# SSD decay rows moved from PE broadcasts to a DRAM round trip, PE warm-up matmuls, gpsimd share of the weight split, and re-homed scratch tiles

A Trainium2 kernel in Tile, reviewed for correctness before it was run.

## The reference

~~~python
import jax, jax.numpy as jnp
from jax import lax
import numpy as np
D_MODEL = 1024
BATCH = 1
SEQ = 512
DEPTH = 1
PLE_DIM = 256
EPS = 1e-6
SSD_HEADDIM = 64
SSD_INNER = D_MODEL
SSD_HEADS = SSD_INNER // SSD_HEADDIM
SSD_GROUPS = 2
SSD_STATE = 128
SSD_CONV = 4
SSD_CHUNK = 128
SSD_CONV_CH = SSD_INNER + 2 * SSD_GROUPS * SSD_STATE
CONF_CH = D_MODEL
CONF_KERNEL = 31
OFF_XBC = SSD_INNER
OFF_DT = OFF_XBC + SSD_CONV_CH
OFF_GLU = OFF_DT + SSD_HEADS
OFF_GATE = OFF_GLU + 2 * CONF_CH
N_IN = OFF_GATE + 2 * D_MODEL
N_GROUPS = 4
EXPERTS_PER_GROUP = 8
N_EXPERTS = N_GROUPS * EXPERTS_PER_GROUP
TOP_K = 2
D_EXPERT = 512
MOE_BLOCK = 256
kernel_name = 'hybrid_ssd_conformer_hmoe_block'
def rms_norm(x, g):
    xf = x.astype(jnp.float32)
    y = xf * lax.rsqrt(jnp.mean(xf * xf, axis=-1, keepdims=True) + EPS)
    return (y * g.astype(jnp.float32)).astype(x.dtype)
def layer_norm(x, g, b):
    xf = x.astype(jnp.float32)
    mu = jnp.mean(xf, axis=-1, keepdims=True)
    xc = xf - mu
    y = xc * lax.rsqrt(jnp.mean(xc * xc, axis=-1, keepdims=True) + EPS)
    return (y * g.astype(jnp.float32) + b.astype(jnp.float32)).astype(x.dtype)
def causal_dwconv(x, w, b):
    k, c = w.shape
    y = lax.conv_general_dilated(
        x, w[:, None, :].astype(x.dtype), window_strides=(1,), padding=((k - 1, 0),),
        dimension_numbers=('NWC', 'WIO', 'NWC'), feature_group_count=c)
    return y + b.astype(x.dtype)
def ssd_chunked(x, dt, a, b_mat, c_mat):
    bsz, seq, h, p = x.shape
    g, n = b_mat.shape[2], b_mat.shape[3]
    r = h // g
    q = SSD_CHUNK
    nc = seq // q
    xdt = (x * dt[..., None]).reshape(bsz, nc, q, g, r, p)
    a_cs = jnp.cumsum((dt * a).reshape(bsz, nc, q, g, r), axis=2)
    bc = b_mat.reshape(bsz, nc, q, g, n)
    cc = c_mat.reshape(bsz, nc, q, g, n)
    causal = jnp.tril(jnp.ones((q, q), dtype=bool))[None, None, :, :, None, None]
    seg = a_cs[:, :, :, None] - a_cs[:, :, None, :]
    decay = jnp.exp(jnp.where(causal, seg, -jnp.inf))
    cb = jnp.einsum('bclgn,bcsgn->bclsg', cc, bc)
    y_diag = jnp.einsum('bclsgr,bcsgrp->bclgrp', cb[..., None] * decay, xdt)
    decay_end = jnp.exp(a_cs[:, :, -1:] - a_cs)
    states = jnp.einsum('bcsgn,bcsgrp->bcgrpn', bc, xdt * decay_end[..., None])
    chunk_decay = jnp.exp(a_cs[:, :, -1])
    def step(carry, inp):
        st, dec = inp
        return carry * dec[..., None, None] + st, carry
    init = jnp.zeros((bsz, g, r, p, n), jnp.float32)
    _, prev = lax.scan(step, init, (jnp.moveaxis(states, 1, 0), jnp.moveaxis(chunk_decay, 1, 0)))
    prev = jnp.moveaxis(prev, 0, 1)
    y_off = jnp.einsum('bclgn,bcgrpn->bclgrp', cc, prev) * jnp.exp(a_cs)[..., None]
    return (y_diag + y_off).reshape(bsz, seq, h, p)
def ssd_branch(proj, conv_w, conv_b, dt_bias, a_log, d_skip, norm_g, w_out):
    bsz, seq, _ = proj.shape
    z = proj[..., :SSD_INNER]
    xbc = jax.nn.silu(causal_dwconv(proj[..., OFF_XBC:OFF_DT], conv_w, conv_b))
    dt_raw = proj[..., OFF_DT:OFF_GLU]
    gn = SSD_GROUPS * SSD_STATE
    xs = xbc[..., :SSD_INNER].astype(jnp.float32).reshape(bsz, seq, SSD_HEADS, SSD_HEADDIM)
    bm = xbc[..., SSD_INNER:SSD_INNER + gn].astype(jnp.float32).reshape(bsz, seq, SSD_GROUPS, SSD_STATE)
    cm = xbc[..., SSD_INNER + gn:].astype(jnp.float32).reshape(bsz, seq, SSD_GROUPS, SSD_STATE)
    dt = jax.nn.softplus(dt_raw.astype(jnp.float32) + dt_bias.astype(jnp.float32))
    a = -jnp.exp(a_log.astype(jnp.float32))
    y = ssd_chunked(xs, dt, a, bm, cm) + d_skip.astype(jnp.float32)[:, None] * xs
    y = y.reshape(bsz, seq, SSD_INNER).astype(proj.dtype)
    y = rms_norm(y * jax.nn.silu(z), norm_g)
    return y @ w_out
def conformer_branch(proj, dw_w, dw_b, ln_g, ln_b, w_out):
    glu = proj[..., OFF_GLU:OFF_GLU + CONF_CH] * jax.nn.sigmoid(proj[..., OFF_GLU + CONF_CH:OFF_GATE])
    c = causal_dwconv(glu, dw_w, dw_b)
    c = jax.nn.silu(layer_norm(c, ln_g, ln_b))
    return c @ w_out
def hier_moe(u, wg, bg, we, be, w_gate, w_up, w_down):
    n, d = u.shape
    g_logits = (u @ wg).astype(jnp.float32) + bg.astype(jnp.float32)
    g_idx = jnp.argmax(g_logits, axis=-1)
    g_prob = jnp.take_along_axis(jax.nn.softmax(g_logits, axis=-1), g_idx[:, None], axis=-1)
    e_logits = ((u @ we).astype(jnp.float32) + be.astype(jnp.float32)).reshape(n, N_GROUPS, EXPERTS_PER_GROUP)
    e_in = jnp.take_along_axis(e_logits, g_idx[:, None, None], axis=1)[:, 0]
    top_v, top_i = lax.top_k(e_in, TOP_K)
    gate_w = jax.nn.softmax(top_v, axis=-1) * g_prob
    expert = g_idx[:, None] * EXPERTS_PER_GROUP + top_i
    n_assign = n * TOP_K
    flat_e = expert.reshape(n_assign)
    order = jnp.argsort(flat_e)
    sorted_e = flat_e[order]
    sorted_tok = order // TOP_K
    sorted_w = gate_w.reshape(n_assign)[order].astype(u.dtype)
    counts = jnp.bincount(flat_e, length=N_EXPERTS)
    padded = (counts + MOE_BLOCK - 1) // MOE_BLOCK * MOE_BLOCK
    pad_end = jnp.cumsum(padded)
    pad_start = pad_end - padded
    start = jnp.cumsum(counts) - counts
    dest = pad_start[sorted_e] + jnp.arange(n_assign) - start[sorted_e]
    n_blocks = -(-n_assign // MOE_BLOCK) + N_EXPERTS
    rows = n_blocks * MOE_BLOCK
    buf = jnp.zeros((rows, d), u.dtype).at[dest].set(u[sorted_tok])
    blk_e = jnp.minimum(jnp.searchsorted(pad_end, jnp.arange(n_blocks) * MOE_BLOCK, side='right'), N_EXPERTS - 1)
    def expert_block(args):
        xb, e = args
        hdn = jax.nn.silu(xb @ w_gate[e]) * (xb @ w_up[e])
        return hdn @ w_down[e]
    yb = lax.map(expert_block, (buf.reshape(n_blocks, MOE_BLOCK, d), blk_e)).reshape(rows, d)
    contrib = yb[dest] * sorted_w[:, None]
    return jnp.zeros((n, d), u.dtype).at[sorted_tok].add(contrib)
def setup_inputs(seed: int = 0) -> dict:
    key = jax.random.key(seed)
    ks = iter(jax.random.split(key, 40))
    f32 = jnp.float32
    def nrm(shape, scale):
        return jax.random.normal(next(ks), shape, f32) * scale
    L = DEPTH
    dt0 = jnp.exp(jax.random.uniform(next(ks), (L, SSD_HEADS), f32, np.log(1e-3), np.log(1e-1)))
    dt_bias = dt0 + jnp.log(-jnp.expm1(-dt0))
    a_log = jnp.log(jax.random.uniform(next(ks), (L, SSD_HEADS), f32, 1.0, 16.0))
    return {
        'x': nrm((BATCH, SEQ, D_MODEL), 1.0),
        'p': nrm((DEPTH, BATCH, SEQ, PLE_DIM), 1.0),
        'norm_mix_g': 1.0 + nrm((L, D_MODEL), 0.01),
        'w_in': nrm((L, D_MODEL, N_IN), D_MODEL ** -0.5),
        'ssd_conv_w': nrm((L, SSD_CONV, SSD_CONV_CH), SSD_CONV ** -0.5),
        'ssd_conv_b': nrm((L, SSD_CONV_CH), 0.01),
        'ssd_dt_bias': dt_bias,
        'ssd_a_log': a_log,
        'ssd_d': 1.0 + nrm((L, SSD_HEADS), 0.1),
        'ssd_norm_g': 1.0 + nrm((L, SSD_INNER), 0.01),
        'w_ssd_out': nrm((L, SSD_INNER, D_MODEL), SSD_INNER ** -0.5),
        'conf_dw_w': nrm((L, CONF_KERNEL, CONF_CH), CONF_KERNEL ** -0.5),
        'conf_dw_b': nrm((L, CONF_CH), 0.01),
        'conf_ln_g': 1.0 + nrm((L, CONF_CH), 0.01),
        'conf_ln_b': nrm((L, CONF_CH), 0.01),
        'w_conf_out': nrm((L, CONF_CH, D_MODEL), CONF_CH ** -0.5),
        'w_o': nrm((L, D_MODEL, D_MODEL), D_MODEL ** -0.5),
        'norm_ffn_g': 1.0 + nrm((L, D_MODEL), 0.01),
        'router_group_w': nrm((L, D_MODEL, N_GROUPS), D_MODEL ** -0.5),
        'router_group_b': nrm((L, N_GROUPS), 0.01),
        'router_expert_w': nrm((L, D_MODEL, N_EXPERTS), D_MODEL ** -0.5),
        'router_expert_b': nrm((L, N_EXPERTS), 0.01),
        'expert_w_gate': nrm((L, N_EXPERTS, D_MODEL, D_EXPERT), D_MODEL ** -0.5),
        'expert_w_up': nrm((L, N_EXPERTS, D_MODEL, D_EXPERT), D_MODEL ** -0.5),
        'expert_w_down': nrm((L, N_EXPERTS, D_EXPERT, D_MODEL), D_EXPERT ** -0.5),
        'norm_ple_g': 1.0 + nrm((L, D_MODEL), 0.01),
        'w_ple_gate': nrm((L, D_MODEL, D_MODEL), D_MODEL ** -0.5),
        'w_ple_proj': nrm((L, PLE_DIM, D_MODEL), PLE_DIM ** -0.5),
        'final_norm_g': 1.0 + nrm((D_MODEL,), 0.01),
    }
def reference(x, p, norm_mix_g, w_in, ssd_conv_w, ssd_conv_b, ssd_dt_bias, ssd_a_log, ssd_d,
              ssd_norm_g, w_ssd_out, conf_dw_w, conf_dw_b, conf_ln_g, conf_ln_b, w_conf_out, w_o,
              norm_ffn_g, router_group_w, router_group_b, router_expert_w, router_expert_b,
              expert_w_gate, expert_w_up, expert_w_down, norm_ple_g, w_ple_gate, w_ple_proj,
              final_norm_g):
    bsz, seq, d = x.shape
    h = x
    for i in range(DEPTH):
        u = rms_norm(h, norm_mix_g[i])
        proj = u @ w_in[i]
        y_ssd = ssd_branch(proj, ssd_conv_w[i], ssd_conv_b[i], ssd_dt_bias[i], ssd_a_log[i],
                           ssd_d[i], ssd_norm_g[i], w_ssd_out[i])
        y_conv = conformer_branch(proj, conf_dw_w[i], conf_dw_b[i], conf_ln_g[i], conf_ln_b[i],
                                  w_conf_out[i])
        gate_ssd = jax.nn.sigmoid(proj[..., OFF_GATE:OFF_GATE + D_MODEL])
        gate_conv = jax.nn.sigmoid(proj[..., OFF_GATE + D_MODEL:])
        h = h + (gate_ssd * y_ssd + gate_conv * y_conv) @ w_o[i]
        u = rms_norm(h, norm_ffn_g[i]).reshape(bsz * seq, d)
        moe = hier_moe(u, router_group_w[i], router_group_b[i], router_expert_w[i],
                       router_expert_b[i], expert_w_gate[i], expert_w_up[i], expert_w_down[i])
        h = h + moe.reshape(bsz, seq, d)
        ple_gate = jax.nn.sigmoid(rms_norm(h, norm_ple_g[i]) @ w_ple_gate[i])
        h = h + (p[i] @ w_ple_proj[i]) * ple_gate
    return rms_norm(h, final_norm_g)
_drawn_inputs = setup_inputs
def setup_inputs(seed=0):
    import zlib
    import numpy as np
    out = dict(_drawn_inputs(seed))
    spreads = {}
    factors = {'norm_mix_g': 2.981,
     'ssd_conv_b': 5.369,
     'ssd_norm_g': 5.177,
     'conf_dw_b': 3.952,
     'conf_ln_g': 6.966,
     'conf_ln_b': 6.421,
     'norm_ffn_g': 3.064,
     'router_group_b': 4.126,
     'router_expert_b': 5.467,
     'norm_ple_g': 64.0,
     'final_norm_g': 30.124,
     'ssd_d': 8.0}
    for name, (base, spread) in spreads.items():
        noise = np.random.default_rng([zlib.crc32(name.encode()), seed]).standard_normal(out[name].shape)
        drawn = base * np.exp(spread * noise) if base else spread * noise
        out[name] = __import__('jax').numpy.asarray(drawn.astype(out[name].dtype))
    for name, factor in factors.items():
        out[name] = (out[name] * factor).astype(out[name].dtype)
    return out
~~~

## The kernel before

This version passed the check below.

Parts that the change does not touch are left out, as marked.

~~~python
from collections import defaultdict
import math
from contextlib import ExitStack
import concourse.bass as bass
import concourse.tile as tile
from concourse import mybir
from concourse._compat import with_exitstack
F32 = mybir.dt.float32
F32R = mybir.dt.float32r
BF = mybir.dt.bfloat16
I32 = mybir.dt.int32
AF = mybir.ActivationFunctionType
OP = mybir.AluOpType
AX = mybir.AxisListType
D = 1024
T = 512
NT = T // 128
KD = D // 128
EPS = 1e-6
INNER = 1024
NH = 16
HD = 64
CONV_CH = 1536
OFF_XBC = INNER
OFF_DT = OFF_XBC + CONV_CH
OFF_GLU = OFF_DT + NH
OFF_GATE = OFF_GLU + 2 * D
NEXP = 32
NGRP = 4
PER = 8
DE = 512
SL = 64
ST = 32
QS = 4 * ST
PLE = 256
CK = 31
_CH = {}
# ... lines 38 to 42 left out
NCHAN = _o
NFIX = 4
PLAN = ["22 22", "22 211", "31 211", "22 211", "31 211", "22 211", "211"]
GROUPS = []
CAP = []
for _g in PLAN:
    GROUPS.append([])
    for _t in _g.split():
        _q = []
        for _n in map(int, _t):
            _q.append((len(CAP), sum(m[2] for m in _q), _n))
            CAP.append(ST * _n)
        assert sum(m[2] for m in _q) == 4
        GROUPS[-1].append(_q)
assert len(CAP) == NEXP
RANK = [0] * NEXP
for _i, _b in enumerate(sorted(range(NEXP), key=lambda b: (b >= NFIX, -CAP[b], b))):
    RANK[_b] = _i
_CST = {}
PAGES = 11
BT = dict(room=8, raw=20, hi=1, page=1.27, mm=3.5, cap=5.0, sp=5, fill=[1.8, 0.9], late=[7, 2])
TUNE = dict(
    seq="x3 u0 x11 u2 x9 x2 x1 u4 x8 x5 x0 x4 u1 x10 x7 x6 u3 ssd z0 z3 z2 z1 u6 u5 u7 g0 g1 g2 c1 c0 c3 g6 "
        "g5 g3 o2 c2 g4 c4 o4 o6 g7 o3 o1 c7 ln o5 o0 c5 o7 c6",
    dt=[1.0, 1.5, 1.5, 6.0, 6.5], stride=3.5, lag=7.0, lead=-4.5, first=0, cb=-2.0, skip=4.0, decay=[0.0, 1.0,
    2.5, 3.5], mix=[1.0, 1.5, 2.5, 3.5], diag=[2.5, 2.5, 4.0, 4.5], sum=[6.0, 5.0], off=[3.5, 6.5], state=[4.5,
    3.5], add=[7.0, 6.5], carry=[6.0, 8.5], gate=7.0, sq=7.5, scale=8.0, norm=[9.5, 9.5], ln1=[0.0, 1.0, 0.0,
    0.0, 1.5, 0.5, 1.0, 2.5], lna=[1.0, 2.0, 1.0, 1.5, 2.0, 2.5, 1.5, 2.5], ln2=2.5, lnr=3.0, ln3=[3.5, 3.5,
    4.5, 5.0, 5.5, 5.5, 5.5, 6.0])
_o = 0
for _n, _w in (("slot", 2 * SL), ("desc", PER), ("sel", NEXP), ("rank", 2 * NEXP), ("addv", NEXP),
               ("eid", 1), ("cap", NEXP), ("cap0", NEXP), ("i2", SL)):
    _CST[_n] = (_o, _w)
    _o += _w
NCST = _o
class Parts:
    def __init__(self, tiles, n):
# ... lines 80 to 84 left out
class Timed:
# ... lines 86 to 89 left out
    def __getattr__(self, name):
        f = getattr(self.eng, name)
        def call(*a, **k):
            o = k["out"] if "out" in k else a[0] if a else None
            if o is not None and hasattr(o, "shape"):
                n = 1
                for v in o.shape[1:]:
# ... lines 97 to 100 left out
class Core:
    def __init__(self, nc):
# ... lines 103 to 105 left out
        self.vector = Timed(nc.vector, self.dve, lambda n, f: n / 960 + (0.13 if f == "scalar_tensor_tensor" else 0.07))
        self.tensor = Timed(nc.tensor, self.pe, lambda n, f: max(0.107, n / 2350))
    def __getattr__(self, name):
        return getattr(self.nc, name)
@with_exitstack
def tile_hybrid(ctx: ExitStack, tc: tile.TileContext, x, p, chan, rowv, rows, cst, w_in, w_ssd, w_conf, w_o,
                rw, eg, eu, ed, w_pg, w_pp, out, dbg=None):
    nc = Core(tc.nc)
    sb = ctx.enter_context(tc.tile_pool(name="sb", bufs=1))
    ps = ctx.enter_context(tc.tile_pool(name="ps", bufs=1, space=bass.MemoryType.PSUM))
    dr = ctx.enter_context(tc.tile_pool(name="dr", bufs=1, space=bass.MemoryType.DRAM))
    ctx.enter_context(tc.manual_schedule())
    def st(shape, dt, tag, bufs=1):
        return sb.tile(shape, dt, name=tag, tag=tag, bufs=bufs)
    def acc():
        return ps.tile([128, 512], F32, name="acc", tag="acc", bufs=6)
    def acc2():
        return ps.tile([128, 512], F32, name="acc2", tag="acc2", bufs=2)
    def mm(o, a, b, start, stop):
        nc.tensor.matmul(o, a, b, start=start, stop=stop)
        if b.dtype == F32:
            nc.pe[0] += max(0.1, 3 * o.shape[-1] / 2370)
    chv = st([128, NCHAN], F32, "chan")
    nc.gpsimd.dma_start(chv, chan)
    def ch(n, i, w=1):
        o = _CH[n][0]
        return chv[:, o + i:o + i + w]
    rwv = st([128, rowv.shape[1]], F32, "rowv")
    nc.gpsimd.dma_start(rwv, rowv.to_broadcast([128, rowv.shape[1]]))
    ident = st([128, 128], F32, "ident")
    nc.gpsimd.memset(ident, 0.0)
    nc.gpsimd.affine_select(out=ident, in_=ident, compare_op=OP.not_equal, fill=1.0, base=0,
                            pattern=[[-1, 128]], channel_multiplier=1)
    tri = st([128, 128], F32, "tri")
    nc.gpsimd.memset(tri, 1.0)
    nc.gpsimd.affine_select(out=tri, in_=tri, compare_op=OP.is_ge, fill=0.0, base=0,
                            pattern=[[1, 128]], channel_multiplier=-1)
    ones = st([128, 128], F32, "ones")
    nc.gpsimd.memset(ones, 1.0)
    identr = st([128, 128], F32R, "identr")
    nc.vector.tensor_copy(identr, ident)
    negm = st([128, 128], F32, "k2", 4)
    nc.gpsimd.memset(negm, 0.0)
    nc.gpsimd.affine_select(out=negm, in_=negm, compare_op=OP.is_ge, fill=-1e30, base=0,
                            pattern=[[1, 128]], channel_multiplier=-1)
    negr = st([128, 128], F32R, "negr")
    nc.vector.tensor_copy(negr, negm)
    def junk():
        return st([128, D], BF, "k2", 4)
    def mean_sq(ss, n, w):
        x = st([128, w], F32, "rsx", 2)
        nc.vector.tensor_scalar(x, ss, 1.0 / n, EPS, op0=OP.mult, op1=OP.add)
        return x
    def rstd_of(x, w):
        i = st([128, w], I32, "rsi")
        nc.vector.tensor_scalar(i, x.bitcast(I32), 1, None, op0=OP.logical_shift_right)
        nc.vector.tensor_scalar(i, i, -1.0, 1597463007.0, op0=OP.mult, op1=OP.add)
        nc.vector.tensor_scalar(x, x, -0.5, None, op0=OP.mult)
        r = st([128, w], F32, "rst", 3)
# ... lines 165 to 175 left out
    def split_t(dsth, dstl, src, g):
        if g is not None:
            nc.scalar.activation(dsth, src, AF.Copy, scale=g)
            nc.vector.scalar_tensor_tensor(dstl, src, g, dsth, op0=OP.mult, op1=OP.subtract)
# ... lines 180 to 182 left out
    pend = {}
    def page(shape, dt, key):
        v = pend.pop(key, None)
        if v is None:
# ... lines 187 to 189 left out
        return v.rearrange("p (a b) -> p a b", b=shape[2]) if len(shape) == 3 else v
    def pages(n, dt):
        k = object()
        return Parts([page([128, 2, T], dt, k) for _ in range(n)], 2)
    al = slice(None)
    LAG = TUNE["lag"]
    LEAD = TUNE["lead"]
# ... lines 197 to 209 left out
    tasks = []
    def task(early, late, cost, f, *a):
        tasks.append((early, late, cost, f, a))
    def pump():
        while state["load"] < len(loads):
# ... lines 215 to 225 left out
            state["load"] += 1
    def free(n):
        state["room"] += n
    def split_hi():
        n = state["split"]
        if n >= len(units):
            return False
        u = units[n]
        if u["lds"] and not u["plain"]:
            ld = u["lds"][0]
            if "t" not in ld:
                pump()
            if "t" not in ld:
                assert n >= NB
                return False
            u["raw"] = ld["t"]
            u["wh"], u["wl"] = [page(list(u["raw"].shape), F32R, n) for _ in range(2)]
            nc.scalar.copy(u["wh"], u["raw"])
        state["split"] += 1
        return True
    def split_lo():
        n = state["lo"]
        if n >= state["split"]:
            return
        state["lo"] += 1
        u = units[n]
        if u["lds"] and not u["plain"]:
            nc.vector.tensor_sub(u["wl"], u["raw"], u["wh"])
            free(1)
    def split():
        split_hi()
        split_lo()
    def issue(n):
        while jobs.get(n):
            f, a = jobs[n].pop(0)
            f(*a)
        balance()
    def mid():
        issue(state["n"] - 0.5)
    def fill_pe(n, room):
        while room > 0:
            t = min((t for t in tasks if t[0] <= n), key=lambda t: t[1], default=None)
            if t is None:
                return
            tasks.remove(t)
            state["credit"] -= t[2]
            room -= t[2]
            t[3](*t[4])
    def after(u):
# ... lines 275 to 277 left out
        state["n"] = n + 1
        state["credit"] = min(state["credit"] + BT["page"] * (2 if u["plain"] else 1) * len(u["lds"]) - u["cost"], BT["cap"])
        while True:
            t = min((t for t in tasks if t[0] <= n), key=lambda t: t[1], default=None)
            if t is None or (state["credit"] <= 0 and t[1] > n):
                break
            tasks.remove(t)
            state["credit"] -= t[2]
            t[3](*t[4])
    def step():
        n = state["n"]
        top = state["top"]
        if n < NB:
            while state["split"] <= min(max(n + 2, 2 * n - NB + BT["sp"]), top):
                split()
        else:
            while state["split"] <= min(top, n + BT["hi"]) and split_hi():
                split_lo()
        pump()
        u = units[n]
        if u["plain"]:
            ws = [ld["t"] for ld in u["lds"]]
            u["mms"](ws)
            free(2 * len(ws))
        elif u["mms"] is not None:
            u["mms"](u["wh"], u["wl"])
        after(u)
    def run(upto=None):
        while state["n"] < (len(units) if upto is None else upto):
            step()
    def block(w, r0, nr, c0, ncol):
        return lambda: w[r0:r0 + nr, c0:c0 + ncol].rearrange("(k p) n -> p k n", p=128)
    P = {}
    def proj(key, w, c0, ah, alo):
        def mms(wh, wl):
            pt = acc()
            P[key] = pt
            for k in range(KD):
                if k == KD // 2:
                    mid()
                mm(pt, wh[:, k, :], ah[al, k, al], k == 0, False)
                mm(pt, wh[:, k, :], alo[al, k, al], False, False)
                mm(pt, wl[:, k, :], ah[al, k, al], False, k == KD - 1)
        return unit(block(w, 0, D, c0, 128), mms)
    def tokproj(key, w, ah, alo, n, done=None, pre=None):
        first = None
        for kb in range(4):
            def mms(wh, wl, kb=kb):
                if kb == 0:
                    P[key, n] = [acc() for _ in range(NT)]
                for c in range(NT):
                    cs = slice(c * 128, (c + 1) * 128)
                    for kk in range(2):
                        k = 2 * kb + kk
                        o = P[key, n][c]
                        mm(o, ah[al, k, cs], wh[:, kk, :], k == 0, False)
                        mm(o, ah[al, k, cs], wl[:, kk, :], False, False)
                        mm(o, alo[al, k, cs], wh[:, kk, :], False, k == KD - 1)
                    if kb == 3 and done is not None:
                        done(c)
            if kb == 3 and pre is not None:
                pre()
            i = unit(block(w, kb * 256, 256, n * 512, 512), mms)
            first = i if first is None else first
        return first
    xl, xn = [Parts([page([128, D], F32, "x") for _ in range(NT)], 1) for _ in range(2)]
    ss = st([128, NT], F32, "ss", 2)
    for c in range(NT):
        nc.sync.dma_start(xl[al, c, al], x[c * 128:(c + 1) * 128, :])
        nc.scalar.activation(junk(), xl[al, c, al], AF.Square, accum_out=ss[:, c:c + 1])
    uh = st([128, KD, T], F32R, "uh")
    ul = st([128, KD, T], F32R, "ul")
    def first_norm():
        pts = [acc() if k < 6 else acc2() for k in range(KD)]
        for c in (0, 1, 3, 2):
            if c in (0, 3):
                b = c // 2 * 2
                r = rstd_of(mean_sq(ss[:, b:b + 2], D, 2), 2)
            if c == 3:
                split_hi()
            if c == 2:
                nc.scalar.activation(xn[al, c, al], xl[al, c, al], AF.Copy, scale=r[:, 0:1])
            else:
                nc.vector.tensor_scalar(xn[al, c, al], xl[al, c, al], r[:, c % 2:c % 2 + 1], None, op0=OP.mult)
            for k in range(KD):
                nc.tensor.transpose(pts[k][:, c * 128:(c + 1) * 128], xn[al, c, slice(k * 128, (k + 1) * 128)], ident)
        split_lo()
        for k in range(KD):
            split_t(uh[:, k, :], ul[:, k, :], pts[k], ch("mix", k))
    cj = [None] * KD
    queues = []
    def fill(n):
        for i in range(n):
            if not queues:
                return
            q = queues[1 if i % 3 == 1 and len(queues) > 1 else 0]
            q.pop(0)()
            if not q:
                queues.remove(q)
    def balance():
        nc.dve[0] = max(nc.dve[0], nc.pe[0] - LAG)
        i = 0
        while queues and nc.dve[0] < nc.pe[0] + LEAD:
            q = queues[1 if i % 3 == 1 and len(queues) > 1 else 0]
            q.pop(0)()
            if not q:
                queues.remove(q)
            i += 1
    ln = {}
    def late():
        if "late" not in ln:
            t = pages(2, F32)
            ln["late"] = [t[al, i, al] for i in range(4)]
        return ln["late"]
    live = [0]
    def room_glu():
        while live[0] >= 3 and queues:
            fill(1)
        live[0] += 1
    def glu(j):
        nb = proj(("b", j), w_in, OFF_GLU + D + 128 * j, uh, ul)
        na = proj(("a", j), w_in, OFF_GLU + 128 * j, uh, ul)
        loc = {}
        def sig():
            g = st([128, CK - 1 + T], F32, "glu", 3)
            nc.gpsimd.memset(g[:, :CK - 1], 0.0)
            nc.scalar.activation(g[:, CK - 1:], P.pop(("b", j)), AF.Tanh, scale=0.5)
            loc["g"] = g
        def mul():
            g = loc["g"]
            nc.vector.scalar_tensor_tensor(g[:, CK - 1:], g[:, CK - 1:], 1.0, P.pop(("a", j)), op0=OP.add, op1=OP.mult)
            def first():
                c = st([128, T], F32, "cj", 9) if j < 6 else late()[j - 6]
                nc.scalar.activation(c, g[:, CK - 1:], AF.Identity, bias=ch("dwb", j),
                                     scale=ch("dww", CK * j + CK - 1))
                cj[j] = c
            def tap(i):
                c = cj[j]
                nc.vector.scalar_tensor_tensor(c, g[:, i:i + T], ch("dww", CK * j + i), c, op0=OP.mult, op1=OP.add)
                if i == CK - 2:
# ... lines 418 to 475 left out
    def z_quarter(i):
        pt = [None, None]
        def mms(kb, wh, wl):
            if kb == 0:
                pt[:] = [acc(), acc()]
            for c in range(NT):
                if c == 2:
                    mid()
                cs = slice(c * 128, (c + 1) * 128)
                o = pt[c // 2][:, (c % 2) * 256:(c % 2 + 1) * 256]
                for kk in range(4):
                    k = 4 * kb + kk
                    mm(o, uh[al, k, cs], wh[:, kk, :], k == 0 and c % 2 == 0, False)
                    mm(o, uh[al, k, cs], wl[:, kk, :], False, False)
                    mm(o, ul[al, k, cs], wh[:, kk, :], False, k == KD - 1 and c % 2 == 1)
        def epi(b):
            nc.scalar.activation(z[:, 2 * b:2 * b + 2, i * 256:(i + 1) * 256],
                                 pt[b].rearrange("p (c n) -> p c n", n=256), AF.Silu)
        for kb in range(2):
            n = unit(block(w_in, kb * 512, 512, i * 256, 256), lambda wh, wl, kb=kb: mms(kb, wh, wl))
        for b in range(2):
            job(n + 1, epi, b)
    dtw = st([128, KD, 16], F32, "k2", 4)
    nc.gpsimd.dma_start(dtw, w_in[:, OFF_DT:OFF_DT + 16].rearrange("(k p) n -> p k n", p=128))
    S = {}
    W = [128, NT, 16]
    def sm(n, b=1):
        return st(W, F32, n, b)
    def dtw_split():
        dtp = st([128, KD, 2, 16], F32R, "m", 2)
        nc.scalar.copy(dtp[:, :, 0, :], dtw)
        nc.vector.tensor_sub(dtp[:, :, 1, :], dtw, dtp[:, :, 0, :])
        S["dtp"] = dtp
    def dt0():
        dtp = S.pop("dtp")
        pt = acc()
        for k in range(KD):
            w = dtp[:, k].rearrange("p a n -> p (a n)")
            mm(pt[:32], w, uh[:, k, :], k == 0, False)
            mm(pt[:32], w, ul[:, k, :], False, k == KD - 1)
        dh = st([32, T], F32, "hm")
        nc.scalar.copy(dh, pt[:32])
        sel2 = st([32, 16], F32, "sel2")
        nc.vector.tensor_add(sel2, ident[:32, :16], ident[:32, 16:32])
        S.update(dh=dh, sel2=sel2)
    def dt1():
        p2 = acc()
        for c in range(NT):
            mm(p2[:, c * 16:(c + 1) * 16], S["dh"][:, c * 128:(c + 1) * 128], S["sel2"], True, True)
        raw = sm("et")
        nc.vector.tensor_add(raw, p2[:, :64].rearrange("p (c n) -> p c n", n=16), rwv[:, None, 0:16].to_broadcast(W))
        e = sm("dtx", 4)
        nc.scalar.activation(e, raw, AF.Abs)
        nc.scalar.activation(e, e, AF.Exp, scale=-1.0)
        ea = st([128, 16], F32, "ea")
        nc.scalar.activation(ea, rwv[:, 16:32], AF.Exp)
        S.update(raw=raw, e=e, ea=ea)
    def dt2():
        raw, e = S["raw"], S["e"]
        q = sm("dtx", 4)
        nc.vector.tensor_scalar(q, e, 2.0, None, op0=OP.add)
# ... lines 537 to 540 left out
        nc.vector.tensor_mul(s2, s, s)
        a = sm("nac")
        nc.vector.tensor_scalar(a, s2, 1.0 / 17, 1.0 / 15, op0=OP.mult, op1=OP.add)
        for m in (13, 11, 9, 7, 5, 3, 1):
            nc.vector.tensor_mul(a, a, s2)
            nc.vector.tensor_scalar(a, a, 1.0 / m, None, op0=OP.add)
        nc.vector.tensor_mul(a, a, s)
        nc.vector.tensor_scalar(raw, raw, 0.0, None, op0=OP.max)
        dt = sm("dt")
        nc.vector.scalar_tensor_tensor(dt, a, 2.0, raw, op0=OP.mult, op1=OP.add)
        dta = sm("dtA")
        nc.vector.scalar_tensor_tensor(dta, dt, -1.0, S["ea"][:, None, :].to_broadcast(W), op0=OP.mult, op1=OP.mult)
        hm = st([48, T], F32R, "hm")
        zt = st([48, T], F32, "prev0")
        nc.vector.memset(zt, 0.0)
        nc.vector.tensor_copy(hm, zt)
        sl = st([48, 16], F32R, "selm")
        nc.vector.tensor_add(sl, ident[:48, :16], ident[:48, 32:48])
        S.update(dt=dt, dta=dta, hm=hm, sl=sl)
    def dt3():
        dta = S["dta"]
        fl = dta.rearrange("p c n -> p (c n)")
        pc = acc()
        mm(pc[:, :64], tri, fl, True, True)
        mm(pc[:, 64:128], ones, fl, True, True)
        ph = acc()
        for c in range(NT):
            mm(ph[:16, c * 128:(c + 1) * 128], dta[:, c, :], tri, True, True)
        S.update(pc=pc, ph=ph)
    def dt4():
        dt, dta, hm, pc, ph = S["dt"], S["dta"], S["hm"], S["pc"], S["ph"]
        acs = pc[:, :64].rearrange("p (c n) -> p c n", n=16)
        tot = pc[:, 64:128].rearrange("p (c n) -> p c n", n=16)
        nac = sm("nac")
        ld = sm("dtx", 4)
        nc.vector.tensor_scalar(nac, acs, -1.0, None, op0=OP.mult)
        et = sm("et")
        nc.scalar.activation(et, acs, AF.Exp)
        wd = sm("wd")
        nc.vector.tensor_add(wd, tot, nac)
        nc.scalar.activation(wd, wd, AF.Exp)
        nc.vector.tensor_mul(wd, wd, dt)
        cd = sm("cd")
        nc.scalar.activation(cd, tot, AF.Exp)
        nc.vector.tensor_scalar(ld, dt, 1e-37, None, op0=OP.max)
        nc.scalar.activation(ld, ld, AF.Ln)
        nc.vector.tensor_add(nac, nac, ld)
        nc.scalar.copy(hm[0:16], ph[:16])
        nc.vector.tensor_sub(hm[32:48], ph[:16], hm[0:16])
        S.update(nac=nac, et=et, wd=wd, cd=cd)
    yhl = {}
    prev = [None, None]
    def r3(v):
        return v.rearrange("p (h q) -> p h q", q=HD)
    B8 = [128, 8, HD]
    C = [dict() for _ in range(NT)]
    def ssd_cb(c):
        cs = slice(c * 128, (c + 1) * 128)
        pcb = acc()
        for g in range(2):
            mm(pcb[:, g * 128:(g + 1) * 128], bt[:, g, cs], ct[:, g, cs], True, True)
        cb = st([128, 2, 128], F32, "cb", 2)
        nc.scalar.copy(cb, pcb[:, :256].rearrange("p (g n) -> p g n", n=128))
        C[c]["cb"] = cb
    def ssd_decay(c, q):
        cs = slice(c * 128, (c + 1) * 128)
        pg = acc()
        mm(pg, identr, negr[:, None, :].to_broadcast([128, 4, 128]), True, False)
        for i in range(4):
            hh = 4 * q + i
            mm(pg[:, i * 128:(i + 1) * 128], S["sl"][:, hh:hh + 1].to_broadcast([48, 128]), S["hm"][:, cs],
               False, i == 3)
        m = st([128, 4, 128], F32, "m", 2)
        for i in range(4):
            hh = 4 * q + i
            nc.scalar.activation(m[:, i, :], pg[:, i * 128:(i + 1) * 128], AF.Exp, bias=S["nac"][:, c, hh:hh + 1])
        C[c]["m", q] = m
    def ssd_mix(c, q):
        m = C[c]["m", q]
        g = q // 2
        nc.vector.tensor_tensor(m, m, C[c]["cb"][:, g:g + 1, :].to_broadcast([128, 4, 128]), op=OP.mult)
    def ssd_diag(c, q):
        if q % 2 == 0:
            C[c]["py", q // 2] = acc2()
        for i in range(4):
            hh = 4 * q + i
            mm(C[c]["py", q // 2][:, (hh % 8) * 64:(hh % 8 + 1) * 64], C[c]["m", q][:, i, :],
               xs[hh // 8][al, c, slice((hh % 8) * 64, (hh % 8 + 1) * 64)], True, True)
    def ssd_skip(c):
        y = st([128, D], F32, "k4", 2)
        for g in range(2):
            gs = slice(g * 512, (g + 1) * 512)
            nc.vector.tensor_tensor(r3(y[:, gs]), r3(xs[g][al, c, al]),
                                    rwv[:, 32 + 8 * g:40 + 8 * g, None].to_broadcast(B8), op=OP.mult)
        C[c]["y"] = y
    def ssd_sum(c, g):
        gs = slice(g * 512, (g + 1) * 512)
        nc.vector.tensor_add(C[c]["y"][:, gs], C[c]["y"][:, gs], C[c].pop(("py", g)))
    def ssd_off(c, g):
        cs = slice(c * 128, (c + 1) * 128)
        po = acc()
        mm(po, ct[:, g, cs], prev[g], True, True)
        t = st([128, T], F32, "k2", 4)
        for i in range(8):
            nc.scalar.activation(t[:, i * HD:(i + 1) * HD], po[:, i * HD:(i + 1) * HD], AF.Copy,
# ... lines 646 to 673 left out
    def ssd_scale(c):
        nc.scalar.activation(C[c]["y"], C[c]["y"], AF.Copy, scale=C[c]["r"])
    def ssd_norm(c, k2):
        if not yhl:
            yhl["h"] = pages(4, F32R)
            yhl["l"] = pages(4, F32R)
        y = C[c]["y"]
        cs = slice(c * 128, (c + 1) * 128)
        pt = acc()
        for kk in range(4):
            k = 4 * k2 + kk
            nc.tensor.transpose(pt[:, kk * 128:(kk + 1) * 128], y[:, k * 128:(k + 1) * 128], ident)
        for kk in range(4):
            k = 4 * k2 + kk
            split_t(yhl["h"][al, k, cs], yhl["l"][al, k, cs], pt[:, kk * 128:(kk + 1) * 128], ch("ssdg", k))
    class Late:
        def __init__(self, key):
            self.key = key
        def __getitem__(self, i):
            return yhl[self.key][i]
    def chunk(c, n):
        js = []
        for name, f in (("cb", ssd_cb), ("skip", ssd_skip), ("decay", ssd_decay), ("mix", ssd_mix), ("diag", ssd_diag),
                        ("sum", ssd_sum), ("off", ssd_off), ("state", ssd_state), ("add", ssd_add),
                        ("carry", ssd_carry), ("gate", ssd_gate), ("sq", ssd_sq), ("scale", ssd_scale),
                        ("norm", ssd_norm)):
            if (name in ("off", "add") and c == 0) or (name in ("state", "carry") and c == NT - 1):
                continue
            o = TUNE[name]
            if isinstance(o, list):
                js.extend((n + v, f, (c, i)) for i, v in enumerate(o))
            else:
                js.append((n + o, f, (c,)))
        b = js[[j[1] for j in js].index(ssd_gate)][0]
        for i, (o, f, a) in enumerate(js):
# ... lines 709 to 715 left out
    def gate_sig1(j):
        if j < 2:
            m1.append(st([128, T], F32, "cj", 9))
        elif j == 2:
            t = pages(2, F32)
            m1.extend(t[al, i, al] for i in range(4))
        elif j == 6:
            m1.extend(late()[2:])
        nc.scalar.activation(m1[j], P.pop(("g", j)), AF.Tanh, scale=0.5)
    def gate_mul(j):
# ... lines 726 to 734 left out
    def gate_ssd(j):
        n = proj(("g", j), w_in, OFF_GATE + 128 * j, uh, ul)
        job(n + 1 if j < 2 else max(n + 1, XD + 0.5), gate_sig1, j)
    def ssd_out(j):
        n = proj(("o", j), w_ssd, 128 * j, Late("h"), Late("l"))
        job(n + 1, gate_mul, j)
        if j == KD - 1:
            job(n, free, 2)
    KIND = {"g": gate_ssd, "c": gate_conv, "u": glu, "o": ssd_out, "x": xbc, "z": z_quarter}
    seq = TUNE["seq"].split()
    at = {}
    n = 0
    for w in seq:
        at[w] = n
        n += {"z": 2, "u": 2}.get(w[0], 1) if w not in ("ssd", "ln") else 0
    f0, NLN = at["ssd"], at["ln"]
    ZD = max(at["z%d" % i] for i in range(4)) + 1
    def halve():
        nc.vector.tensor_scalar(ch("dww", 0, KD * CK), ch("dww", 0, KD * CK), 0.5, None, op0=OP.mult)
    job(0, halve)
    job(0, dtw_split)
    js = [(at["x3"] + o, f, ()) for o, f in zip(TUNE["dt"], (dt0, dt1, dt2, dt3, dt4))]
    for c in range(NT):
        js.extend(chunk(c, f0 + c * TUNE["stride"]))
    XD = math.ceil(max(j[0] for j in js if j[1] in (ssd_diag, ssd_skip)))
    if TUNE["first"]:
        step_jobs(js)
    for w in seq:
        if w not in ("ssd", "ln"):
            KIND[w[0]](int(w[1:]))
    if not TUNE["first"]:
        step_jobs(js)
    def ln0():
        while queues:
            fill(2)
        pm = acc()
        mm(pm, ones, ln["sum"], True, True)
        ln["pm"] = pm
    def ln1(j):
        nc.vector.scalar_tensor_tensor(cj[j], ln["pm"], -1.0 / D, cj[j], op0=OP.mult, op1=OP.add)
        t = ln["sum"] if j == 0 else st([128, T], F32, "k2", 4)
        nc.scalar.activation(t, cj[j], AF.Square)
        ln["sq", j] = t
    def ln_add(j):
        if j == 0:
            ln["pv"] = acc()
        t = ln.pop(("sq", j))
        for c in range(NT):
            mm(ln["pv"][:, c:c + 1], t[:, c * 128:(c + 1) * 128], ones[:, 0:1], j == 0 and c == 0,
               j == KD - 1 and c == NT - 1)
    def ln2():
        r = rstd_of(mean_sq(ln["pv"][:, :NT], D, NT), NT)
        t = st([128, NT, 128], F32, "hm")
        w = [128, NT, 128]
# ... lines 789 to 822 left out
    def conv_out(n):
        pt = []
        def mms(kb, wh, wl):
            if kb == 0:
                pt.extend(acc2() if n == 0 and i < 2 else acc() for i in range(4))
# ... lines 828 to 858 left out
    def p_load():
        pj["p"] = page([128, NT, PLE], F32, "p")
        nc.gpsimd.dma_start(pj["p"], p.rearrange("(c t) n -> t c n", t=128))
    def p_tr(k):
        pt = acc()
        for c in range(NT):
            nc.tensor.transpose(pt[:, c * 128:(c + 1) * 128], pj["p"][:, c, k * 128:(k + 1) * 128], ident)
        if k == 0:
            pj["h"], pj["l"] = [page([128, 2, T], F32R, "ph") for _ in range(2)]
        split_t(pj["h"][:, k, :], pj["l"][:, k, :], pt, None)
    def p_mm(c, wh, wl):
        pj["s"] = pt = acc()
        cs = slice(c * 128, (c + 1) * 128)
        for k in range(2):
            mm(pt, pj["h"][:, k, cs], wh[:, k, :], k == 0, False)
            mm(pt, pj["h"][:, k, cs], wl[:, k, :], False, False)
            mm(pt, pj["l"][:, k, cs], wh[:, k, :], False, k == 1)
    def p_out(n, c):
        if c % 2 == 0:
            pj["o", n, c // 2] = page([128, 2, T], F32, "po")
        nc.scalar.activation(pj["o", n, c // 2][:, c % 2, :], pj.pop("s"), AF.Copy, scale=0.5)
    NO = len(units)
    tokproj("o2", w_o, Mix("h"), Mix("l"), 0)
    tokproj("o2", w_o, Mix("h"), Mix("l"), 1, lambda c: rout_tok(c))
    job(NO, load_h)
    NB = len(units)
    for i in range(4, 0, -1):
        job(NB - i, free, 2 if i > 1 else BT["raw"] - BT["room"] - 6)
    def add_h(c, n):
        hv = hh_["h"][:, c, n * 512:(n + 1) * 512]
        nc.vector.tensor_add(hv, hv, P["o2", n][c])
    R = {}
    def rout_load():
        gf = st([128, D], F32, "bt")
        nc.gpsimd.dma_start(gf, rows[0:1, :].to_broadcast([128, D]))
        rws = st([128, KD, 36], F32, "glu", 3)
        nc.gpsimd.dma_start(rws, rw.rearrange("(k p) n -> p k n", p=128))
        R.update(gf=gf, rws=rws)
    def rout_scale():
        rws = R["rws"]
# ... lines 899 to 901 left out
    def rout_sq(c, n):
        hv = hh_["h"][:, c, n * 512:(n + 1) * 512]
        j = st([128, 512], BF, "k2", 4)
        nc.scalar.activation(j, hv, AF.Square, accum_out=R["ss"][:, c, n:n + 1])
    def rout_tr(c, n):
        hv = hh_["h"][:, c, n * 512:(n + 1) * 512]
        pt = acc()
        for k in range(4):
            nc.tensor.transpose(pt[:, k * 128:(k + 1) * 128], hv[:, k * 128:(k + 1) * 128], ident)
        t = st([128, 4, 128], F32, "k2", 4)
        nc.scalar.copy(t, pt.rearrange("p (k n) -> p k n", n=128))
        R["t", c, n] = t
    def rout_mm(c, n):
# ... lines 915 to 938 left out
    CS = {}
# ... lines 940 to 949 left out
    def cs_(n):
        o, w = _CST[n]
        return CS["t"][:, o:o + w]
    def small(shape):
        n = 1
        for v in shape[1:]:
# ... lines 956 to 975 left out
    G = {}
# ... lines 977 to 984 left out
    XT = {}
    HT = {}
    PG = {}
    PY = {}
    GW = {gi: QS * len(g) for gi, g in enumerate(GROUPS)}
# ... lines 990 to 1104 left out
    def p_unit(n):
        def mms(wh, wl):
            for c in range(NT):
                p_mm(c, wh, wl)
                p_out(n, c)
        return unit(lambda: w_pp.rearrange("(k p) n -> p k n", p=128)[:, :, n * 512:(n + 1) * 512], mms, 5.5)
    def fill_now(room):
        fill_pe(state["n"], room)
    combined = NB + 4
# ... lines 1114 to 1161 left out
    NC = len(units)
    E = {}
    def e_sq(c, n):
        hv = hh_["h"][:, c, n * 512:(n + 1) * 512]
        j = st([128, 512], BF, "k2", 4)
        nc.scalar.activation(j, hv, AF.Square, accum_out=E["ss"][:, c, n:n + 1])
    def e_rstd(cs):
        t = st([128, len(cs)], F32, "dt")
        nc.vector.scalar_tensor_tensor(t, E["ss"][:, cs[0]:cs[-1] + 1, 1], 1.0 / D, E["x"][:, cs[0]:cs[-1] + 1],
# ... lines 1171 to 1179 left out
    def e_tr(k):
# ... lines 1181 to 1186 left out
        split_t(E["h"][:, k, :], E["l"][:, k, :], pt, ch("pleg", k))
    def e_mm(o, c, k, wh, wl):
        cs = slice(c * 128, (c + 1) * 128)
        mm(o, E["h"][:, k, cs], wh, k == 0, False)
        mm(o, E["h"][:, k, cs], wl, False, False)
        mm(o, E["l"][:, k, cs], wh, False, k == KD - 1)
    def e_gate(c, n, pt, cols=slice(0, 512)):
        sg = st([128, T], F32, "k2", 4)[:, cols]
        nc.scalar.activation(sg, pt, AF.Tanh, scale=E["r"][:, c:c + 1])
# ... lines 1196 to 1215 left out
    def e_unit(n, kb):
        def first(wh, wl):
            if kb == 0:
                P["pg", 0] = [acc() for _ in range(NT)]
            for c in range(NT):
                for kk in range(2):
                    e_mm(P["pg", 0][c], c, 2 * kb + kk, wh[:, kk, :], wl[:, kk, :])
        def second(wh, wl):
            E["w", kb] = wh, wl
            if kb < 3:
# ... lines 1226 to 1250 left out
    NE = len(units)
# ... lines 1252 to 1440 left out
    with tc.For_i(0, n_ext):
# ... lines 1442 to 1502 left out
        nc.vector.tensor_add(gt, gt, pg[:SL, 1:2])
        def piece(w, shape, r0):
            t = st(shape, F32, "k4", 2)
            v = w[bass.ds(ereg, 1)].rearrange("o a n -> (o a) n")
# ... lines 1507 to 1582 left out
_INS = ["x", "p", "chan", "rowv", "rows", "cst", "w_in", "w_ssd_out", "w_conf_out", "w_o", "rw", "eg", "eu", "ed",
        "w_ple_gate", "w_ple_proj"]
def layout(i):
# ... lines 1586 to 1606 left out
    put("slot", np.tile(np.arange(1, 2 * SL + 1), (128, 1)))
    put("desc", np.tile(np.arange(PER, 0, -1), (128, 1)))
    put("sel", p64[:, None] % NEXP == e32[None])
    put("rank", np.where(p64[:, None] // NEXP == p64[None] // NEXP, np.array(RANK)[p64 % NEXP][None], -1))
    put("addv", np.tile(31 - e32 + np.where(e32 < NFIX, (NFIX - e32) * 65536, 0), (128, 1)))
    put("cap", np.tile([32 * (c + 1) - 0.5 + (65536 * (NFIX - b) if b < NFIX else 0) for b, c in enumerate(CAP)],
                       (128, 1)))
    put("cap0", np.tile(CAP, (128, 1)))
# ... lines 1615 to 1623 left out
def kernel(**inputs):
# ... lines 1625 to 1628 left out
    args = [nc.dram_tensor(n, arrays[n].shape, mybir.dt.from_np(arrays[n].dtype), kind="ExternalInput").ap()
            for n in _INS]
    args.append(nc.dram_tensor("out", (T, D), F32, kind="ExternalOutput").ap())
# ... lines 1632 to 1636 left out
~~~

## The change

The change takes the SSD decay matrix off the tensor engine. The cumulative `dt*a` rows are written once to a DRAM tile, read back broadcast over 128 partitions, masked causally on gpsimd and exponentiated in place on the scalar engine. Dummy identity matmuls warm the PE before the first transposes, and half of the low-part weight subtractions move to gpsimd. The late conv and gate tiles reuse the SSD `bt` and `btok` slots, so two half-pages of load room return earlier. The last projection splits its weights further ahead.

~~~diff
--- before.py
+++ after.py
@@ -63,9 +63,9 @@
 BT = dict(room=8, raw=20, hi=1, page=1.27, mm=3.5, cap=5.0, sp=5, fill=[1.8, 0.9], late=[7, 2])
 TUNE = dict(
     seq="x3 u0 x11 u2 x9 x2 x1 u4 x8 x5 x0 x4 u1 x10 x7 x6 u3 ssd z0 z3 z2 z1 u6 u5 u7 g0 g1 g2 c1 c0 c3 g6 "
         "g5 g3 o2 c2 g4 c4 o4 o6 g7 o3 o1 c7 ln o5 o0 c5 o7 c6",
-    dt=[1.0, 1.5, 1.5, 6.0, 6.5], stride=3.5, lag=7.0, lead=-4.5, first=0, cb=-2.0, skip=4.0, decay=[0.0, 1.0,
+    dt=[1.0, 1.5, 1.5, 6.0, 6.5], stride=3.5, lag=7.0, lead=-4.5, first=0, cb=-2.0, skip=4.0, rows=[-2.0, -1.0, 0.5, 1.5], decay=[0.0, 1.0,
     2.5, 3.5], mix=[1.0, 1.5, 2.5, 3.5], diag=[2.5, 2.5, 4.0, 4.5], sum=[6.0, 5.0], off=[3.5, 6.5], state=[4.5,
     3.5], add=[7.0, 6.5], carry=[6.0, 8.5], gate=7.0, sq=7.5, scale=8.0, norm=[9.5, 9.5], ln1=[0.0, 1.0, 0.0,
     0.0, 1.5, 0.5, 1.0, 2.5], lna=[1.0, 2.0, 1.0, 1.5, 2.0, 2.5, 1.5, 2.5], ln2=2.5, lnr=3.0, ln3=[3.5, 3.5,
     4.5, 5.0, 5.5, 5.5, 5.5, 6.0])
@@ -125,14 +125,12 @@
         nc.tensor.matmul(o, a, b, start=start, stop=stop)
         if b.dtype == F32:
             nc.pe[0] += max(0.1, 3 * o.shape[-1] / 2370)
     chv = st([128, NCHAN], F32, "chan")
-    nc.gpsimd.dma_start(chv, chan)
     def ch(n, i, w=1):
         o = _CH[n][0]
         return chv[:, o + i:o + i + w]
     rwv = st([128, rowv.shape[1]], F32, "rowv")
-    nc.gpsimd.dma_start(rwv, rowv.to_broadcast([128, rowv.shape[1]]))
     ident = st([128, 128], F32, "ident")
     nc.gpsimd.memset(ident, 0.0)
     nc.gpsimd.affine_select(out=ident, in_=ident, compare_op=OP.not_equal, fill=1.0, base=0,
                             pattern=[[-1, 128]], channel_multiplier=1)
@@ -143,14 +141,15 @@
     ones = st([128, 128], F32, "ones")
     nc.gpsimd.memset(ones, 1.0)
     identr = st([128, 128], F32R, "identr")
     nc.vector.tensor_copy(identr, ident)
-    negm = st([128, 128], F32, "k2", 4)
-    nc.gpsimd.memset(negm, 0.0)
-    nc.gpsimd.affine_select(out=negm, in_=negm, compare_op=OP.is_ge, fill=-1e30, base=0,
-                            pattern=[[1, 128]], channel_multiplier=-1)
-    negr = st([128, 128], F32R, "negr")
-    nc.vector.tensor_copy(negr, negm)
+    nc.gpsimd.dma_start(chv, chan)
+    nc.gpsimd.dma_start(rwv, rowv.to_broadcast([128, rowv.shape[1]]))
+    def warm(n, pt=None):
+        pt = acc() if pt is None else pt
+        for _ in range(n):
+            nc.nc.tensor.matmul(pt, identr, identr[:, None, :].to_broadcast([128, pt.shape[1] // 128, 128]), start=True,
+                             stop=True)
     def junk():
         return st([128, D], BF, "k2", 4)
     def mean_sq(ss, n, w):
         x = st([128, w], F32, "rsx", 2)
@@ -249,9 +248,9 @@
             return
         state["lo"] += 1
         u = units[n]
         if u["lds"] and not u["plain"]:
-            nc.vector.tensor_sub(u["wl"], u["raw"], u["wh"])
+            (nc.gpsimd if n < NB and n % 2 == 1 else nc.vector).tensor_sub(u["wl"], u["raw"], u["wh"])
             free(1)
     def split():
         split_hi()
         split_lo()
@@ -290,9 +289,9 @@
         if n < NB:
             while state["split"] <= min(max(n + 2, 2 * n - NB + BT["sp"]), top):
                 split()
         else:
-            while state["split"] <= min(top, n + BT["hi"]) and split_hi():
+            while state["split"] <= min(top, n + (BT["hi"] if n < NC else 6)) and split_hi():
                 split_lo()
         pump()
         u = units[n]
         if u["plain"]:
@@ -348,8 +347,9 @@
     uh = st([128, KD, T], F32R, "uh")
     ul = st([128, KD, T], F32R, "ul")
     def first_norm():
         pts = [acc() if k < 6 else acc2() for k in range(KD)]
+        warm(12, pts[7])
         for c in (0, 1, 3, 2):
             if c in (0, 3):
                 b = c // 2 * 2
                 r = rstd_of(mean_sq(ss[:, b:b + 2], D, 2), 2)
@@ -385,10 +385,10 @@
             i += 1
     ln = {}
     def late():
         if "late" not in ln:
-            t = pages(2, F32)
-            ln["late"] = [t[al, i, al] for i in range(4)]
+            ts = [st([128, 2, T], F32, n) for n in ("bt", "btok")]
+            ln["late"] = [t[:, i, :] for t in ts for i in range(2)]
         return ln["late"]
     live = [0]
     def room_glu():
         while live[0] >= 3 and queues:
@@ -495,9 +495,9 @@
             n = unit(block(w_in, kb * 512, 512, i * 256, 256), lambda wh, wl, kb=kb: mms(kb, wh, wl))
         for b in range(2):
             job(n + 1, epi, b)
     dtw = st([128, KD, 16], F32, "k2", 4)
-    nc.gpsimd.dma_start(dtw, w_in[:, OFF_DT:OFF_DT + 16].rearrange("(k p) n -> p k n", p=128))
+    nc.scalar.dma_start(dtw, w_in[:, OFF_DT:OFF_DT + 16].rearrange("(k p) n -> p k n", p=128))
     S = {}
     W = [128, NT, 16]
     def sm(n, b=1):
         return st(W, F32, n, b)
@@ -549,15 +549,9 @@
         dt = sm("dt")
         nc.vector.scalar_tensor_tensor(dt, a, 2.0, raw, op0=OP.mult, op1=OP.add)
         dta = sm("dtA")
         nc.vector.scalar_tensor_tensor(dta, dt, -1.0, S["ea"][:, None, :].to_broadcast(W), op0=OP.mult, op1=OP.mult)
-        hm = st([48, T], F32R, "hm")
-        zt = st([48, T], F32, "prev0")
-        nc.vector.memset(zt, 0.0)
-        nc.vector.tensor_copy(hm, zt)
-        sl = st([48, 16], F32R, "selm")
-        nc.vector.tensor_add(sl, ident[:48, :16], ident[:48, 32:48])
-        S.update(dt=dt, dta=dta, hm=hm, sl=sl)
+        S.update(dt=dt, dta=dta)
     def dt3():
         dta = S["dta"]
         fl = dta.rearrange("p c n -> p (c n)")
         pc = acc()
@@ -567,9 +561,9 @@
         for c in range(NT):
             mm(ph[:16, c * 128:(c + 1) * 128], dta[:, c, :], tri, True, True)
         S.update(pc=pc, ph=ph)
     def dt4():
-        dt, dta, hm, pc, ph = S["dt"], S["dta"], S["hm"], S["pc"], S["ph"]
+        dt, dta, pc, ph = S["dt"], S["dta"], S["pc"], S["ph"]
         acs = pc[:, :64].rearrange("p (c n) -> p c n", n=16)
         tot = pc[:, 64:128].rearrange("p (c n) -> p c n", n=16)
         nac = sm("nac")
         ld = sm("dtx", 4)
@@ -584,11 +578,13 @@
         nc.scalar.activation(cd, tot, AF.Exp)
         nc.vector.tensor_scalar(ld, dt, 1e-37, None, op0=OP.max)
         nc.scalar.activation(ld, ld, AF.Ln)
         nc.vector.tensor_add(nac, nac, ld)
-        nc.scalar.copy(hm[0:16], ph[:16])
-        nc.vector.tensor_sub(hm[32:48], ph[:16], hm[0:16])
-        S.update(nac=nac, et=et, wd=wd, cd=cd)
+        ht = st([16, T], F32, "hm")
+        nc.scalar.copy(ht, ph[:16])
+        hd = dr.tile([NT, NH * 128], F32, name="hd")
+        nc.gpsimd.dma_start(hd.rearrange("c (h t) -> h c t", t=128), ht.rearrange("h (c t) -> h c t", t=128))
+        S.update(nac=nac, et=et, wd=wd, cd=cd, hd=hd)
     yhl = {}
     prev = [None, None]
     def r3(v):
         return v.rearrange("p (h q) -> p h q", q=HD)
@@ -601,21 +597,20 @@
             mm(pcb[:, g * 128:(g + 1) * 128], bt[:, g, cs], ct[:, g, cs], True, True)
         cb = st([128, 2, 128], F32, "cb", 2)
         nc.scalar.copy(cb, pcb[:, :256].rearrange("p (g n) -> p g n", n=128))
         C[c]["cb"] = cb
+    def ssd_rows(c, q):
+        m = st([128, 4, 128], F32, *(("m", 2) if q % 2 else ("cj", 9)))
+        nc.scalar.dma_start(m.rearrange("p h t -> p (h t)"),
+                            S["hd"][c:c + 1, q * 512:(q + 1) * 512].to_broadcast([128, 512]))
+        nc.gpsimd.affine_select(out=m, in_=m, compare_op=OP.is_ge, fill=-1e30, base=0, pattern=[[0, 4], [1, 128]],
+                                channel_multiplier=-1)
+        C[c]["m", q] = m
     def ssd_decay(c, q):
-        cs = slice(c * 128, (c + 1) * 128)
-        pg = acc()
-        mm(pg, identr, negr[:, None, :].to_broadcast([128, 4, 128]), True, False)
+        m = C[c]["m", q]
         for i in range(4):
             hh = 4 * q + i
-            mm(pg[:, i * 128:(i + 1) * 128], S["sl"][:, hh:hh + 1].to_broadcast([48, 128]), S["hm"][:, cs],
-               False, i == 3)
-        m = st([128, 4, 128], F32, "m", 2)
-        for i in range(4):
-            hh = 4 * q + i
-            nc.scalar.activation(m[:, i, :], pg[:, i * 128:(i + 1) * 128], AF.Exp, bias=S["nac"][:, c, hh:hh + 1])
-        C[c]["m", q] = m
+            nc.scalar.activation(m[:, i, :], m[:, i, :], AF.Exp, bias=S["nac"][:, c, hh:hh + 1])
     def ssd_mix(c, q):
         m = C[c]["m", q]
         g = q // 2
         nc.vector.tensor_tensor(m, m, C[c]["cb"][:, g:g + 1, :].to_broadcast([128, 4, 128]), op=OP.mult)
@@ -692,9 +687,9 @@
         def __getitem__(self, i):
             return yhl[self.key][i]
     def chunk(c, n):
         js = []
-        for name, f in (("cb", ssd_cb), ("skip", ssd_skip), ("decay", ssd_decay), ("mix", ssd_mix), ("diag", ssd_diag),
+        for name, f in (("cb", ssd_cb), ("skip", ssd_skip), ("rows", ssd_rows), ("decay", ssd_decay), ("mix", ssd_mix), ("diag", ssd_diag),
                         ("sum", ssd_sum), ("off", ssd_off), ("state", ssd_state), ("add", ssd_add),
                         ("carry", ssd_carry), ("gate", ssd_gate), ("sq", ssd_sq), ("scale", ssd_scale),
                         ("norm", ssd_norm)):
             if (name in ("off", "add") and c == 0) or (name in ("state", "carry") and c == NT - 1):
@@ -756,8 +751,9 @@
     js = [(at["x3"] + o, f, ()) for o, f in zip(TUNE["dt"], (dt0, dt1, dt2, dt3, dt4))]
     for c in range(NT):
         js.extend(chunk(c, f0 + c * TUNE["stride"]))
     XD = math.ceil(max(j[0] for j in js if j[1] in (ssd_diag, ssd_skip)))
+    job(XD + 1, free, 2)
     if TUNE["first"]:
         step_jobs(js)
     for w in seq:
         if w not in ("ssd", "ln"):
@@ -882,9 +878,9 @@
     tokproj("o2", w_o, Mix("h"), Mix("l"), 1, lambda c: rout_tok(c))
     job(NO, load_h)
     NB = len(units)
     for i in range(4, 0, -1):
-        job(NB - i, free, 2 if i > 1 else BT["raw"] - BT["room"] - 6)
+        job(NB - i, free, 2 if i > 1 else BT["raw"] - BT["room"] - 8)
     def add_h(c, n):
         hv = hh_["h"][:, c, n * 512:(n + 1) * 512]
         nc.vector.tensor_add(hv, hv, P["o2", n][c])
     R = {}
~~~

## The check

The check is the build for the chip, then a run in the instruction-level simulator with its race detector on. The run must end, and the outputs must be finite and agree with the reference within bounds. The ways it can end:

A. it passes
B. a data race: two accesses to the same memory (SBUF, PSUM or DRAM) that nothing orders, a PSUM bank conflict among them
C. a semaphore race: a wait that different increments can meet, or an increment or clear that is not ordered with a wait and can change what the wait sees
D. deadlock or hang: instructions wait on each other for ever, whether the build finds the cycle, the simulator stops, or the run times out
E. NaN or inf turns up in an output or on the way
F. wrong values: finite, but they differ from the reference by more than the check allows
G. a read of memory that was never written or still holds another tile's data, or an access out of bounds
H. the build refuses the kernel: no space, an operand or instruction that the hardware rules do not allow, or a check of the builder such as low-precision accumulation
I. the chip stops the program with an error

## The review, before the run

Instructions are emitted in code order under `manual_schedule`, and Tile adds the semaphores. The main hazard is a tile first written while its tag has no slot whose readers have all been emitted.

**`m` slots (2 bufs).** From `seq`, `f0` is 22, and chunks start at 22, 25.5, 29 and 32.5. Odd-q tiles live from `ssd_rows` to `ssd_diag`:
- Chunk 0: [21, 24.5] and [23.5, 26.5].
- Chunk 1: [24.5, 28] and [27, 30].
- Chunk 2: [28, 31.5] and [30.5, 33.5].
- Chunk 3: [31.5, 35] and [34, 37].

There are ties at 24.5, 28 and 31.5. `js.extend(chunk(c, ...))` lists the older chunk's diag first and `issue` pops from the front, so two slots suffice if the unseen `step_jobs` keeps that order.

**`cj` slots (9 bufs).** Even-q lives are [20, 24.5], [22.5, 26], [23.5, 28], [26, 29.5], [27, 31.5], [29.5, 33], [30.5, 35] and [33, 36.5], at most three at once.
- Until about 33 the conv holds five `cj` tiles (u0, u2, u4, u1, u3). If the LN sum also sits in this tag, the total is 9.
- - At 35 there are six conv tiles, the sum and one row tile, 8.
- `m1[0]` comes at 37 and `m1[1]` at 38, after the last row tile is released.

It fits with no slack.

**`late()` in `bt` and `btok`.** `cj[6]` and `cj[7]` live in `bt`. The last visible `bt` read is `ssd_cb(3)` at 30.5, while u6's second unit is 31, so its `first()` follows. `btok` is last read by `ssd_carry` for chunk 2 at 37.5. Its new tile is first written by `gate_sig1(6)` at 43. Calling `tile()` earlier does no harm, because the slot is taken at first write.

The next `bt` user is `gf` in `rout_load`, which must be emitted after the last LN job at 55 + 6 = 61. Its job number is not shown. It is defined after `NO`, beside `job(NO, load_h)`, so a later time is likely. This place deserves the least trust.

**Page credit.** The new `free, 2` at XD+1 = 38 is balanced by `- 8` replacing `- 6`, so the total credit is unchanged. The extra pair of raw halves replaces the page that `late()` used to hold.

**Look-ahead of 6 after NC.** Eight gate-weight units remain. Seven hi/lo pages, one raw page and two `po` pages make ten of 11, if a page holds two halves. `NC` and `NB` are closure names that must be bound before stepping and before `first_norm` calls `split_lo`. The ordering of declarations suggests they are.

**DRAM tile `hd`.** One gpsimd DMA writes it at 6.5 and scalar-queue DMAs read it from 20. Both go through a Tile DRAM tile, so the read waits for completion. The layout agrees: `hd[c, h*128+t] = ht[h, c*128+t]`, and the read at `q*512` gives heads 4q to 4q+3.

**Mask.** The predicate `-p + t >= 0` keeps t ≥ p, matching the removed `negm`. Exp of about -1e30 gives 0, so no NaN arises. The old zero-padded `hm` and `sl` disappear with their readers.

**Warm-up.** The 12 matmuls write `pts[7]` before the transposes on the same in-order engine. The Trainium skill's PSUM page says a first-flag matmul clears written-bits over the bank. Other reused `acc` banks already receive transposes after matmuls. The operand form matches the removed `identr`/`negr` matmul.

**gpsimd `tensor_sub`.** All operands are SBUF pages, so the PSUM ban does not apply. The F32R output keeps the dtype the matmul expects. Pages are released only after this reader.

**Others.** `chan` and `rowv` are still loaded before any use. `dtw` on the scalar queue keeps its access pattern. `hm` is reused in order: `dh`, `ht`, then the LN tile. PSUM stays at 6 + 2 banks, and known SBUF tags do not grow. Decay values now stay in fp32 rather than a hi/lo F32R pair, so router decisions should not suffer.

Chances: A 74%, B 3%, C 1%, D 9%, E 1%, F 4%, G 3%, H 4%, I 1%.

Forecast: A

## The result

The version passed the check. It also gave the right result on a Trainium2 chip.

## Which parts matter

Each of these was run through the same check:

- the change without its part at lines 499 to 559 (from `nc.gpsimd.dma_start(dtw, w_in[:, OFF_DT:OFF_DT + 16].rearrange("(k p) `) of the kernel before: passed the check

## Why

The version passed, and no run failed, so what follows is read from the code. The one run with a part left out says which piece is not needed.

**Row round trip.** `dt4` writes `hd` with `nc.gpsimd.dma_start(hd.rearrange("c (h t) -> h c t", t=128), ...)`, at 0 + 6.5. The first `ssd_rows` reads it at 22 - 2 = 20 from the scalar queue. Both go through one tracked DRAM tile, so the read waits for the write's completion. The layouts match: `q * 512` in row `c` is head 4q, time 0. Writing `(t h)` there would give wrong decays (not run).

**Mask before exp.** `affine_select` keeps t ≥ p, the same condition as the removed `negm`, and it runs before the in-place `AF.Exp`. Exp of about -1e30 is 0. Masked positions have a rising exponent, so exp first and zero afterwards could overflow (not run).

**`m`, two slots.** At 24.5 the tiles of (chunk 0, q1) and (chunk 0, q3) are live, and (chunk 1, q1) wants a slot. `ssd_diag` for (0, 1) has the same time. `js.extend(chunk(c, ...))` adds chunk 0 first and `issue` pops from the front, so the release comes first if the omitted `step_jobs` keeps list order. In the reverse order the waiter, the row DMA of (1, 1), would stand in the code ahead of the matmuls that free the holder, the tile of (0, 1). With each engine kept in code order, that DMA would hold up what stands behind it on the scalar queue until those matmuls, on the tensor engine, have run (not run).

**`cj`, nine slots.** At most three row tiles are live at once, ending at 36.5. Five conv tiles are live up to 34 and six from 35, when only one row tile remains. `m1[0]` starts at 37. With a sum tile in this tag the count reaches nine. Starting the gates a unit sooner would still give nine beside the last row tile; two units sooner, `m1[1]` at 36 would make ten (not run).

**`bt` and `btok`.** `ssd_cb(3)` reads `bt` at 30.5. The second matmul unit of `u6` is unit 31, and its `first()` follows `mul`. `btok` is last read by `ssd_carry` at 37.5 and written again by `gate_sig1(6)` at 43. A slot is taken at the first write, so the early `tile()` call inside `late()` costs nothing. `gf` also uses `bt`. The pass shows that its load fits, but its job time is in omitted lines.

**Page credit.** From the one-off frees in the printed lines, the 2 of `ssd_out` among them: before, 2 + 2·3 + (20 - 8 - 6) = 14; after, 2 + 2 + 2·3 + (20 - 8 - 8) = 14. Adding `free, 2` without the `- 8` would let loads claim one page that the old accounting never granted (not run).

**Warm-up.** `warm(12, pts[7])` stands before the transpose loop, on the same engine and tile. The transposes overwrite all four column blocks. Placed between them and the `split_t` loop, it would replace the normalised data in `pts[7]` with identity values (not run).

**Low-part subtraction on gpsimd.** All three operands are SBUF pages, so the PSUM ban does not apply, and Tile orders its writes against the matmuls. `NB` is read there before `first_norm` ends; the build shows it is bound.

**Left-out run.** With the old `dtw` queue and the old `hm`, `zt` and `sl` tiles back, the check still passed. The move to the scalar queue is therefore not needed to pass the check, and the removed tiles were dead once `ssd_decay` stopped reading them.

The other parts were not removed one at a time, so how tight each slot count really is stays unproved. No timing is shown.

## On a chip

This version also gave the right result on a Trainium2 chip, so the two agree here. The `hd` round trip keeps to the rule of the Trainium skill's page "DMA: Bandwidth & Descriptors" that DMAs are ordered only by the full completion semaphore, not by queue: the read waits for the write's completion.

## The review in hindsight

The forecast of A was right. The step that decided it was the slot arithmetic: listing the life of every row tile, finding the ties at 24.5, 28 and 31.5, and closing them with "`js.extend(chunk(c, ...))` lists the older chunk's diag first". Separating the `tile()` call from the first write closed the `btok` question in the same way.

The credit check, "balanced by `- 8` replacing `- 6`", agrees with the sum of 14 before and after. The review marked its open ends fairly: `step_jobs`, the tag of the LN sum and the time of `gf` all lie in omitted lines.

One small gap is that it listed the ties for `m` but not those for `cj` at 26, 29.5 and 33. With nine slots in use, those would depend on the same list order at 33 only if the conv tile of `u5` were written by then. The run passed, so nothing came of it.

## What to carry to other kernels

When a change moves work into slots that other tiles already use, write down the first write and last reader of each tile as times, and look hardest at equal times, where only emission order separates release from claim. When a value goes through DRAM between two DMA queues, check that the tracked tile orders them, since a queue does not, and then check the two rearranges against each other. When buffer credit is returned in a new place, sum all the returns before and after. A passing run with a part of the change left out, as with `dtw` and the old `hm` tiles here, shows that the part is not needed to pass that check.
